# Attention stage: deeper pair pipeline, earlier q/k loads, and re-divided PSUM banks and score buffers

A Trainium2 kernel in raw Bass, reviewed for correctness before it was run.

## The reference

~~~python
import math
import jax, jax.numpy as jnp
from jax import lax
import numpy as np
D_MODEL = 1024
BATCH = 1
SEQ = 4096
DEPTH = 1
DEC_BATCH = 1
DEC_SEQ = 2048
PAST_LEN = 128
HEAD_DIM = 64
N_ATTN_HEADS = 12
D_ATTN = N_ATTN_HEADS * HEAD_DIM
N_FOURIER_GROUPS = 4
FOURIER_GROUP = 64
D_FOURIER = N_FOURIER_GROUPS * FOURIER_GROUP
D_MIX = D_ATTN + D_FOURIER
D_IN_PROJ = 4 * D_ATTN + 2 * D_FOURIER
PATTERNS = ((128, 1), (512, 4), (2048, 16))
BLOCK = 64
N_BUCKETS = 32
MAX_DISTANCE = 1024
RMS_EPS = 1e-6
NEG = -1e30
kernel_name = "hybrid_dilated_attn_fnet_encoder"
def rmsnorm(x, g):
    xf = x.astype(jnp.float32)
    y = xf * lax.rsqrt(jnp.mean(xf * xf, axis=-1, keepdims=True) + RMS_EPS) * g.astype(jnp.float32)
    return y.astype(x.dtype)
def t5_bucket(rel):
    half = N_BUCKETS // 2
    max_exact = half // 2
    ret = jnp.where(rel > 0, half, 0)
    n = jnp.abs(rel)
    nf = jnp.maximum(n, 1).astype(jnp.float32)
    large = max_exact + (jnp.log(nf / max_exact) / math.log(MAX_DISTANCE / max_exact)
                         * (half - max_exact)).astype(jnp.int32)
    large = jnp.minimum(large, half - 1)
    return ret + jnp.where(n < max_exact, n, large)
def dilated_window_attention(q, k, v, rel_bias, window, dil):
    B, S, H, Dh = q.shape
    half = window // (2 * dil)
    L = S // dil
    nb = -(-L // BLOCK)
    Lp = nb * BLOCK
    def to_residue(t):
        return t.reshape(B, L, dil, H, Dh).transpose(0, 2, 1, 3, 4)
    qr, kr, vr = to_residue(q), to_residue(k), to_residue(v)
    qb = jnp.pad(qr, ((0, 0), (0, 0), (0, Lp - L), (0, 0), (0, 0))).reshape(B, dil, nb, BLOCK, H, Dh)
    def key_blocks(t):
        tp = jnp.pad(t, ((0, 0), (0, 0), (BLOCK, Lp - L + BLOCK), (0, 0), (0, 0)))
        tp = tp.reshape(B, dil, nb + 2, BLOCK, H, Dh)
        return jnp.concatenate([tp[:, :, 0:nb], tp[:, :, 1:nb + 1], tp[:, :, 2:nb + 2]], axis=3)
    kb, vb = key_blocks(kr), key_blocks(vr)
    a = jnp.arange(BLOCK, dtype=jnp.int32)[:, None]
    c = jnp.arange(3 * BLOCK, dtype=jnp.int32)[None, :]
    rel = c - BLOCK - a
    band = jnp.abs(rel) <= half
    key_pos = jnp.arange(nb, dtype=jnp.int32)[:, None] * BLOCK + jnp.arange(3 * BLOCK, dtype=jnp.int32)[None, :] - BLOCK
    in_range = (key_pos >= 0) & (key_pos < L)
    mask = band[None] & in_range[:, None, :]
    bias = rel_bias[t5_bucket(rel * dil)].astype(jnp.float32).transpose(2, 0, 1)
    scale = 1.0 / math.sqrt(Dh)
    s = jnp.einsum('brnqhd,brnkhd->brnhqk', qb, kb, preferred_element_type=jnp.float32) * scale + bias
    s = jnp.where(mask[:, None], s, NEG)
    lse = jax.nn.logsumexp(s, axis=-1)
    p = jnp.exp(s - lse[..., None])
    o = jnp.einsum('brnhqk,brnkhd->brnqhd', p.astype(vb.dtype), vb, preferred_element_type=jnp.float32)
    o = o.reshape(B, dil, Lp, H, Dh)[:, :, :L].transpose(0, 2, 1, 3, 4).reshape(B, S, H, Dh)
    lse = lse.transpose(0, 1, 2, 4, 3).reshape(B, dil, Lp, H)[:, :, :L].transpose(0, 2, 1, 3).reshape(B, S, H)
    return o, lse
def encoder_layer(x, norm_g, w_in, q_g, k_g, rel_bias, w_four, w_out):
    B, S, _ = x.shape
    h = rmsnorm(x, norm_g)
    proj = h @ w_in
    q, k, v, g_attn, u, g_four = jnp.split(
        proj, [D_ATTN, 2 * D_ATTN, 3 * D_ATTN, 4 * D_ATTN, 4 * D_ATTN + D_FOURIER], axis=-1)
    q = rmsnorm(q.reshape(B, S, N_ATTN_HEADS, HEAD_DIM), q_g)
    k = rmsnorm(k.reshape(B, S, N_ATTN_HEADS, HEAD_DIM), k_g)
    v = v.reshape(B, S, N_ATTN_HEADS, HEAD_DIM)
    outs, lses = [], []
    for window, dil in PATTERNS:
        o, l = dilated_window_attention(q, k, v, rel_bias, window, dil)
        outs.append(o)
        lses.append(l)
    wts = jax.nn.softmax(jnp.stack(lses), axis=0)
    attn = jnp.einsum('pbsh,pbshd->bshd', wts, jnp.stack(outs))
    attn = attn.reshape(B, S, D_ATTN).astype(x.dtype) * jax.nn.silu(g_attn)
    uf = u.astype(jnp.float32).reshape(B, S, N_FOURIER_GROUPS, FOURIER_GROUP)
    mixed = jnp.fft.fftn(uf, axes=(1, 3), norm="ortho").real
    four = jnp.einsum('bsgc,gce->bsge', mixed.astype(x.dtype), w_four).reshape(B, S, D_FOURIER)
    four = four * jax.nn.silu(g_four)
    y = jnp.concatenate([attn, four], axis=-1) @ w_out
    return x + y
def setup_inputs(seed: int = 0) -> dict:
    key = jax.random.key(seed)
    ks = jax.random.split(key, 10)
    f32 = jnp.float32
    x_prompt = jax.random.normal(ks[0], (BATCH, SEQ, D_MODEL), f32)
    x_sample = jax.random.normal(ks[1], (DEC_BATCH, DEC_SEQ, D_MODEL), f32)
    norm_g = 1.0 + 0.01 * jax.random.normal(ks[2], (DEPTH, D_MODEL), f32)
    w_in = jax.random.normal(ks[3], (DEPTH, D_MODEL, D_IN_PROJ), f32) * D_MODEL ** -0.5
    q_norm_g = 1.0 + 0.01 * jax.random.normal(ks[4], (DEPTH, HEAD_DIM), f32)
    k_norm_g = 1.0 + 0.01 * jax.random.normal(ks[5], (DEPTH, HEAD_DIM), f32)
    rel_bias = 0.1 * jax.random.normal(ks[6], (N_BUCKETS, N_ATTN_HEADS), f32)
    w_four = jax.random.normal(ks[7], (DEPTH, N_FOURIER_GROUPS, FOURIER_GROUP, FOURIER_GROUP), f32) * FOURIER_GROUP ** -0.5
    w_out = jax.random.normal(ks[8], (DEPTH, D_MIX, D_MODEL), f32) * D_MIX ** -0.5
    return {"x_prompt": x_prompt, "x_sample": x_sample, "norm_g": norm_g, "w_in": w_in,
            "q_norm_g": q_norm_g, "k_norm_g": k_norm_g, "rel_bias": rel_bias,
            "w_four": w_four, "w_out": w_out}
def reference(x_prompt, x_sample, norm_g, w_in, q_norm_g, k_norm_g, rel_bias, w_four, w_out):
    y_prompt = x_prompt
    y_sample = x_sample
    for layer in range(DEPTH):
        y_prompt = encoder_layer(y_prompt, norm_g[layer], w_in[layer], q_norm_g[layer], k_norm_g[layer],
                                 rel_bias, w_four[layer], w_out[layer])
        y_sample = encoder_layer(y_sample, norm_g[layer], w_in[layer], q_norm_g[layer], k_norm_g[layer],
                                 rel_bias, w_four[layer], w_out[layer])
    return (y_prompt, y_sample)
_drawn_inputs = setup_inputs
def setup_inputs(seed=0):
    import zlib
    import numpy as np
    out = dict(_drawn_inputs(seed))
    spreads = {}
    factors = {'norm_g': 8.0, 'q_norm_g': 8.0, 'k_norm_g': 8.0, 'rel_bias': 8.0}
    for name, (base, spread) in spreads.items():
        noise = np.random.default_rng([zlib.crc32(name.encode()), seed]).standard_normal(out[name].shape)
        drawn = base * np.exp(spread * noise) if base else spread * noise
        out[name] = __import__('jax').numpy.asarray(drawn.astype(out[name].dtype))
    for name, factor in factors.items():
        out[name] = (out[name] * factor).astype(out[name].dtype)
    return out
~~~

## The kernel before

This version passed the check below.

Parts that the change does not touch are left out, as marked.

~~~python
import math
from contextlib import ExitStack
import numpy as np
import concourse.bass as bass
from concourse import mybir
from concourse.alu_op_type import AluOpType as ALU
F32 = mybir.dt.float32
F32R = mybir.dt.float32r
ACT = mybir.ActivationFunctionType
AX = mybir.AxisListType
P = 128
D = 1024
HD = 64
NH = 12
DA = NH * HD
NG = 4
DF = NG * HD
SEQS = (4096, 2048)
BASES = (0, 4096)
TOKENS = sum(SEQS)
TILES = TOKENS // P
KC = D // P
HALF = 2 * DA + DF
BANK = 512
BUCKETS = 32
MAX_DISTANCE = 1024
EPS = 1e-6
NEG = -1e30
DILS = (1, 4, 16)
REACH = 64
LINE = 384
VW = HD + 1
VROW = (NH + 1) * VW
OROW = NH * VW + NH
PAIRS = NH // 2
N2 = 64
def t5_bucket(rel):
    half = BUCKETS // 2
    exact = half // 2
# ... lines 40 to 44 left out
def constants():
    rel = np.arange(LINE) - (LINE // 2 - 1)
    onehot = np.zeros((BUCKETS + 1, len(DILS) * LINE), np.float32)
    for i, dil in enumerate(DILS):
        for j, r in enumerate(rel):
            row = t5_bucket(np.asarray(r * dil)) if abs(r) <= REACH else BUCKETS
            onehot[row, i * LINE + j] = 1.0 if abs(r) <= REACH else NEG
    a = 2 * np.pi * np.outer(np.arange(HD), np.arange(HD)) / HD
    two = np.eye(2)
# ... lines 54 to 65 left out
class Core:
    def __init__(self, nc, io):
        self.nc, self.io, self.keep = nc, io, ExitStack()
    def sb(self, stack, name, shape, dt=F32):
        return stack.enter_context(self.nc.sbuf_tensor(name, shape, dt))
    def ps(self, stack, name):
        return stack.enter_context(self.nc.psum_tensor(name, [P, BANK], F32))
    def sem(self, name):
        return self.keep.enter_context(self.nc.semaphore(name))
def build(nc, io):
    core = Core(nc, io)
    with core.keep:
# ... lines 78 to 83 left out
        core.dram = {k: nc.dram_tensor("scratch_" + k, s, F32, kind="Internal").ap() for k, s in scratch.items()}
# ... lines 85 to 94 left out
def setup(core):
# ... lines 96 to 98 left out
    with ExitStack() as st:
# ... lines 100 to 113 left out
        def _(sp):
            sp.dma_start(core.ident[:], io["c_ident"]).then_inc(loaded, 16)
            sp.dma_start(onehot[:], io["c_onehot"]).then_inc(loaded, 16)
            sp.dma_start(chan[:], io["c_chan"]).then_inc(loaded, 16)
            sp.wait_ge(cleared, 2)
            sp.dma_start(rel[0:BUCKETS, :], io["rel_bias"]).then_inc(loaded, 16)
            for g in range(NG):
                lo = HD * (g % 2)
                sp.dma_start(wf[lo:lo + HD, g // 2, lo:lo + HD], io["w_four"][g]).then_inc(loaded, 16)
            sp.wait_ge(line_out, 1)
            for i in range(len(DILS)):
                sp.dma_start(dram["line"][i], line[:, i * LINE:(i + 1) * LINE].rearrange("h (a j) -> h a j", a=1)
                             .broadcast_to([NH, P, LINE])).then_inc(stored, 16)
            sp.wait_ge(stored, 16 * len(DILS))
        @block.tensor
        def _(pe):
# ... lines 130 to 138 left out
        def _(dve):
            dve.wait_ge(mm_done, len(DILS) + 2 * 2)
            for i in range(len(DILS)):
                last = dve.tensor_copy(line[:, i * LINE:(i + 1) * LINE], ps_line[i][0:NH, 0:LINE])
# ... lines 143 to 145 left out
def project(core, half):
    nc, io, dram = core.nc, core.io, core.dram
    name = lambda n: f"p{half}_{n}"
    S = lambda n: core.sem(name(n))
# ... lines 150 to 172 left out
    X_LINKS, C_LINKS = 5, 6
    TILE_LINKS = X_LINKS + 3 * C_LINKS
# ... lines 175 to 182 left out
    with ExitStack() as st:
# ... lines 184 to 207 left out
        def _(pool):
            if half == 1:
                for i in range(2):
                    pool.memset(rows[i][:], 1.0).then_inc(ones_done, 1)
        @block.sync
        def _(sp):
            def load_x(t, s):
                if not early(t):
                    sp.wait_ge(h_done, t - 1)
                sp.dma_start(x[s][:], io["x"][bass.ds(t * P, P), :]).then_inc(x_in[s], 16)
            with nc.allow_non_contiguous_dma(reason="a gain per channel, 4 KiB in all"):
                sp.dma_start(gain[:], io["norm_g"].rearrange("(k p) -> p k", p=P)).then_inc(gain_in, 16)
            load_x(0, 0)
            w_rows = io["w_in"].rearrange("(k p) n -> p k n", p=P)
# ... lines 222 to 228 left out
            def step(t, s):
# ... lines 230 to 234 left out
                if half == 0:
                    sp.dma_start(dram["q"][to, :], rows[s][:, 0:DA]).then_inc(stored[s], 16)
                    sp.dma_start(dram["k"][to, :], rows[s][:, DA:2 * DA]).then_inc(stored[s], 16)
                    sp.dma_start(dram["ab"][to, :], ab[s][:]).then_inc(stored[s], 16)
                else:
                    sp.dma_start(dram["v"][to, :], rows[s][:]).then_inc(stored[s], 16)
                    sp.dma_start(dram["gate"][to, :], gate[s][:]).then_inc(stored[s], 16)
            tiles(sp, step)
            for s in range(2):
                sp.wait_ge(stored[s], 16 * n_stores * (TILES // 2))
        @block.tensor
        def _(pe):
            def turn(t, s):
                pe.wait_ge(h_done, t + 1)
                if not early(t):
# ... lines 250 to 292 left out
        def _(act):
# ... lines 294 to 298 left out
            def split(t, s):
                for j in range(2):
# ... lines 301 to 303 left out
                    for k in range(4):
                        ins = act.activation(h_hi[s][:, 4 * j + k, :], ps_t[2 * s + j][:, k * P:(k + 1) * P],
                                             ACT.Copy, scale=gain[:, 4 * j + k:4 * j + k + 1])
                    ins.then_inc(hi_done, 1)
            def head_squares(t, c):
                act.wait_ge(mm_done[c], t + 1)
                act.activation(squares[:], ps[c][:], ACT.Square).then_inc(sq_done, 1)
                act.wait_ge(mean_done, norm_c_nr(t, c))
                act.activation(root[:], mean[:], ACT.Sqrt).then_inc(root_done, 1)
            def values(t, s, c):
                if c == 0 and not early(t):
                    act.wait_ge(stored[s], slot_stores(t, s))
                n = 8 if c == 0 else 4
                act.activation(rows[s][:, 0:NH * VW].rearrange("p (h w) -> p h w", w=VW)[:, 8 * c:8 * c + n, 0:HD],
                               ps[c][:, 0:n * HD].rearrange("p (h w) -> p h w", w=HD),
                               ACT.Copy).then_inc(out_done[0] if c == 0 else v_tail_done, 1)
            def gate_exp(t, c):
                lo = 4 * HD if c == 1 else 0
                before = {3: 2, 1: 3, 2: 1}[c]
                if not (first(t) and c == 3):
                    act.wait_ge(out_done[before], t if c == 3 else t + 1)
                act.activation(expo[:, lo:width[c]], ps[c][:, lo:width[c]], ACT.Exp,
                               scale=-1.0).then_inc(expo_done, 1)
            def step(t, s):
                if not last(t):
# ... lines 329 to 341 left out
            def split_w(n):
                c, ks = units[n]
                act.wait_ge(w_in[n % 2], 16 * (n // 2 + 1))
                act.activation(w_hi[:, ks, c * BANK:c * BANK + width[c]], stage[n % 2][:, :, 0:width[c]],
                               ACT.Copy).then_inc(w_hi_done, 1)
            act.wait_ge(gain_in, 16)
            if half == 0:
# ... lines 349 to 358 left out
        def _(dve):
# ... lines 360 to 383 left out
            def split(t, s):
                for j in range(2):
                    dve.wait_ge(hi_done, t * 2 + j + 1)
                    for k in range(4):
                        kk = 4 * j + k
# ... lines 389 to 392 left out
            def slot_free(t, s):
                if not early(t):
                    dve.wait_ge(stored[s], slot_stores(t, s))
            def head_norm(t, s, c, links):
                dve.wait_ge(sq_done, norm_c_nr(t, c))
# ... lines 398 to 423 left out
            def step(t, s):
                links = t * TILE_LINKS + 2 * X_LINKS - (X_LINKS if last(t) else 0)
                if half == 0:
                    dve.wait_ge(mm_done[3], t + 1)
                    dve.tensor_copy(u[:], ps[3][:, 0:DF]).then_inc(u_done, 1)
                if not last(t):
                    split(t + 1, 1 - s)
                if half == 0:
                    for c in range(3):
# ... lines 433 to 436 left out
                        if c == 0:
                            dve.wait_ge(ut_done, t + 1)
                            dve.tensor_copy(ut[:], ps[3][:, DF:2 * DF]).then_inc(ut_copied, 1)
                        if c == 1:
                            dve.wait_ge(ab_done, t + 1)
                            dve.tensor_copy(ab[s][:], ps[3][:]).then_inc(out_done[3], 1)
                else:
                    for n, c in enumerate((3, 1, 2)):
# ... lines 445 to 459 left out
def fourier(core, name, seq, base):
    nc, io, dram = core.nc, core.io, core.dram
    S = lambda n: core.sem(f"four_{name}_{n}")
# ... lines 463 to 468 left out
    with ExitStack() as st:
# ... lines 470 to 483 left out
        def _(sp):
# ... lines 485 to 495 left out
            for b in range(2):
# ... lines 497 to 502 left out
                sp.dma_start(out[:, b * half_k:(b + 1) * half_k, :],
                             y.rearrange("p (k c) -> p k c", c=DF)[:, b * half_k:(b + 1) * half_k, :]).then_inc(stored, 16)
            sp.wait_ge(stored, 32)
        @block.tensor
        def _(pe):
            pe.wait_ge(table_in, 32)
            for i in range(groups):
                if i % per_piece == 0:
                    pe.wait_ge(z_in[i // per_piece], 32)
                if i >= 8:
                    pe.wait_ge(first_out, i - 7)
                pe.matmul(ps[i % 8][0:rows, :], first[:], z[:, i * BANK:(i + 1) * BANK],
                          start=True, stop=True).then_inc(first_done, 1)
            pe.wait_ge(first_out, groups)
            for i in range(pairs):
# ... lines 518 to 521 left out
                for j in range(2):
                    k1 = 2 * i + j
                    kk = k1 % half_k
                    ins = pe.matmul(ps[i % 8][0:N2, j * DF:(j + 1) * DF], second[:, k1 * N2:(k1 + 1) * N2],
                                    g2[:, kk * DF:(kk + 1) * DF], start=True, stop=True)
                ins.then_inc(second_done, 1)
        @block.vector
        def _(dve):
            for i in range(groups):
                dve.wait_ge(first_done, i + 1)
                dve.tensor_copy(g[:, i * BANK:(i + 1) * BANK], ps[i % 8][0:rows, :]).then_inc(first_out, 1)
            for i in range(pairs):
                dve.wait_ge(second_done, i + 1)
                dve.tensor_copy(y[:, i * BANK:(i + 1) * BANK], ps[i % 8][0:N2, :]).then_inc(second_out, 1)
class Group:
    def __init__(self, dil, n, start, lo, hi):
        self.dil, self.n, self.start, self.lo, self.w = dil, n, start, lo, hi - lo
        self.chunks = [min(P, self.w - at) for at in range(0, self.w, P)]
        self.loads = 1 + 2 * len(self.chunks)
class Place:
    def __init__(self, grp, i, s, base, before, following):
        self.grp, self.i, self.s, self.base, self.before, self.following = grp, i, s, base, before, following
        self.nr = i + base
    def pair(self, p_):
        return self.i * PAIRS + (self.base * PAIRS + p_)
    def ahead(self, p_):
        if p_ < PAIRS:
            return self, p_
        if not (isinstance(self.i, int) and self.i == self.grp.n - 1):
            return Place(self.grp, self.i + 1, 1 - self.s, self.base, self.before, self.following), p_ - PAIRS
        return self.following and (self.following, p_ - PAIRS)
def tile_groups():
    a, b = SEQS
    inner, head, tail, alone = (0, 256), (64, 256), (0, 192), (64, 192)
    lane = lambda i, d: i % d
    step = lambda i, d: i // d
    return [
        Group(1, 2, lambda i: i * a, *head),
        Group(1, 2, lambda i: i * b + (a - P), *tail),
        Group(1, a // P - 2, lambda i: i * P + P, *inner),
        Group(1, b // P - 2, lambda i: i * P + (a + P), *inner),
        Group(4, 4 * (a // P // 4 - 2), lambda i: step(i, 4) * (4 * P) + lane(i, 4) + 4 * P, *inner),
        Group(4, 4 * (b // P // 4 - 2), lambda i: step(i, 4) * (4 * P) + lane(i, 4) + (a + 4 * P), *inner),
        Group(4, 8, lambda i: step(i, 4) * a + lane(i, 4), *head),
        Group(4, 8, lambda i: step(i, 4) * b + lane(i, 4) + (a - 4 * P), *tail),
        Group(16, 16, lambda i: i, *head),
        Group(16, 16, lambda i: i + a // 2, *tail),
        Group(16, 16, lambda i: i + a, *alone),
    ]
def attention(core):
    nc, io, dram = core.nc, core.io, core.dram
    S = lambda n: core.sem("att_" + n)
    table_in, bias_in, gain_done, cleared = S("table_in"), [S(f"bias_in{i}") for i in range(3)], S("gain_done"), S("cleared")
    w_in, w_hi_done, w_lo_done = S("w_in"), S("w_hi_done"), S("w_lo_done")
    hi_done = S("hi_done")
    rows_in, stored = [S("rows_in0"), S("rows_in1")], [S("stored0"), S("stored1")]
    waited = S("waited")
    turned, qk_copied, scored, biased = S("turned"), S("qk_copied"), S("scored"), S("biased")
    exp_done, p_turned, p_copied, pv_done, o_copied = (S(n) for n in
                                                       ("exp_done", "p_turned", "p_copied", "pv_done", "o_copied"))
    with ExitStack() as st:
        sb = lambda n, shape, dt=F32: core.sb(st, "att_" + n, shape, dt)
        bias = sb("bias", [P, len(DILS), NH, 2 * P])
        gain_q, gain_k, gain = sb("gain_q", [P, 1]), sb("gain_k", [P, 1]), sb("gain", [P, 1])
        zeros = sb("zeros", [P, 2, P])
        q = [sb(f"q{i}", [P, DA]) for i in range(2)]
        k = [sb(f"k{i}", [P, 2, DA]) for i in range(2)]
        v = [sb(f"v{i}", [P, 2, VROW]) for i in range(2)]
        o = [sb(f"o{i}", [P, OROW]) for i in range(2)]
        stage = sb("stage", [P, KC, D])
        q_hi = [sb(f"q_hi{i}", [P, 2, P], F32R) for i in range(2)]
        q_lo = [sb(f"q_lo{i}", [P, 2, P], F32R) for i in range(2)]
        k_hi = [sb(f"k_hi{i}", [P, 2 * P], F32R) for i in range(2)]
        k_lo = [sb(f"k_lo{i}", [P, 2 * P], F32R) for i in range(2)]
        q_all = [sb(f"q_all{i}", [P, 2, P]) for i in range(2)]
        k_all = [sb(f"k_all{i}", [P, P]) for i in range(2)]
        s_b = [sb(f"s_b{i}", [P, 2, 2 * P]) for i in range(2)]
        p = [sb(f"p{i}", [P, 2, 2 * P]) for i in range(2)]
        p_t = [sb(f"p_t{i}", [P, 2, 2, P]) for i in range(2)]
        ps_t, ps_p = core.ps(st, "att_ps_t"), core.ps(st, "att_ps_p")
        ps_s = [[core.ps(st, f"att_ps_s{i}{j}") for j in range(2)] for i in range(2)]
        ps_o = [core.ps(st, f"att_ps_o{i}") for i in range(2)]
        block = st.enter_context(nc.Block())
        groups = tile_groups()
        split_at = [n for n in range(1, 9)]
        def runs(engine, prologue, tile, between=None):
            done, loads = 0, [0, 0]
            starts = []
            for grp in groups:
                starts.append((done, tuple(loads)))
                done += grp.n
                for s in range(2):
                    loads[s] += 16 * grp.loads * (grp.n // 2)
            prologue(Place(groups[0], 0, 0, 0, (0, 0), None))
            for n, grp in enumerate(groups):
                if between:
                    between(n)
                base, before = starts[n]
                following = Place(groups[n + 1], 0, 0, *starts[n + 1], None) if n + 1 < len(groups) else None
                half = grp.n // 2
                if half > 1:
                    with engine.Fori(0, half - 1) as it:
                        for s in range(2):
                            tile(Place(grp, it * 2 + s, s, base, before, following), True)
                for s in range(2):
                    tile(Place(grp, grp.n - 2 + s, s, base, before, following), False)
        def wait(engine, semaphore, count):
            if not isinstance(count, int) or count > 0:
                engine.wait_ge(semaphore, count)
        @block.sync
        def _(sp):
            sp.dma_start(gain_q[0:HD, :], io["q_norm_g"].rearrange("(p a) -> p a", a=1)).then_inc(table_in, 16)
            sp.dma_start(gain_q[HD:P, :], io["q_norm_g"].rearrange("(p a) -> p a", a=1)).then_inc(table_in, 16)
            sp.dma_start(gain_k[0:HD, :], io["k_norm_g"].rearrange("(p a) -> p a", a=1)).then_inc(table_in, 16)
            sp.dma_start(gain_k[HD:P, :], io["k_norm_g"].rearrange("(p a) -> p a", a=1)).then_inc(table_in, 16)
            def load(at, i, s):
                grp, row = at.grp, at.grp.start(i)
                wait(sp, pv_done, i * PAIRS + PAIRS * (at.base - 1))
                sp.dma_start(q[s][:], dram["q"][bass.ds(row, P, grp.dil), :]).then_inc(rows_in[s], 16)
                for j, n in enumerate(grp.chunks):
                    key = row + (grp.lo - REACH + j * P) * grp.dil
                    sp.dma_start(k[s][0:n, j, :], dram["k"][bass.ds(key, n, grp.dil), :]).then_inc(rows_in[s], 16)
                    sp.dma_start(v[s][0:n, j, :], dram["v"][bass.ds(key, n, grp.dil), :]).then_inc(rows_in[s], 16)
            def prologue(at):
                load(at, 0, 0)
                load(at, 1, 1)
                for i in range(len(DILS)):
                    src = bass.AP(dram["line"].tensor, i * NH * P * LINE + LINE // 2 - 1 - REACH,
                                  [[LINE - 1, P], [P * LINE, NH], [1, 2 * P]])
                    sp.dma_start(bias[:, i, :, :], src).then_inc(bias_in[i], 16)
                for k_ in range(KC):
                    sp.dma_start(stage[:, k_, :], io["w_out"][k_ * P:(k_ + 1) * P, :]).then_inc(w_in, 16)
            def tile(at, more):
                if more:
                    load(at, at.i + 2, at.s)
                elif at.following:
                    load(at.following, at.s, at.s)
                wait(sp, o_copied, at.i * 2 + 2 * (at.base + 1))
                wait(sp, biased, at.i * NH + NH * (at.base + 1))
                sp.dma_start(dram["o"][DILS.index(at.grp.dil), bass.ds(at.grp.start(at.i), P, at.grp.dil), :],
                             o[at.s][:]).then_inc(stored[at.s], 16)
            runs(sp, prologue, tile)
            for s in range(2):
                sp.wait_ge(stored[s], 16 * len(DILS) * TILES // 2)
        @block.gpsimd
        def _(pool):
            pool.memset(zeros[:], 0.0).then_inc(cleared, 1)
            for i in range(2):
                pool.memset(q_all[i][:], 0.0).then_inc(cleared, 1)
        @block.tensor
        def _(pe):
            def turn(at, p_):
                grp, s, g = at.grp, at.s, at.pair(p_)
                if p_ == 0:
                    pe.wait_ge(rows_in[s], (at.i - s) * (8 * grp.loads) + (16 * grp.loads + at.before[s]))
                wait(pe, qk_copied, g)
                cols = slice(p_ * P, (p_ + 1) * P)
                to = 0
                for j, n in enumerate(grp.chunks):
                    pe.transpose(ps_t[:, to:to + n], k[s][0:n, j, cols], core.ident[0:n, 0:n])
                    to += n
                pe.transpose(ps_t[:, 2 * P:3 * P], q[s][:, cols], core.ident[:]).then_inc(turned, 1)
            def score(at, p_):
                w, g, b = at.grp.w, at.pair(p_), p_ % 2
                pe.wait_ge(qk_copied, g + 1)
                for e in range(2):
                    wait(pe, biased, g * 2 + (e - 3))
                    to = ps_s[b][e][:, 0:w]
                    if w == P:
                        ins = pe.matmul(to, q_all[b][:, e, :], k_all[b][:], start=True, stop=True)
                    else:
                        for n, (x, y) in enumerate(((q_hi, k_hi), (q_hi, k_lo), (q_lo, k_hi))):
                            ins = pe.matmul(to, x[b][:, e, :], y[b][:, 0:w], start=(n == 0), stop=(n == 2))
                    ins.then_inc(scored, 1)
            def turn_p(at, p_):
                g = at.pair(p_)
                wait(pe, p_copied, g)
                for e in range(2):
                    pe.wait_ge(exp_done, g * 2 + (e + 1))
                    for j, n in enumerate(at.grp.chunks):
                        ins = pe.transpose(ps_p[0:n, (2 * e + j) * P:(2 * e + j + 1) * P],
                                           p[p_ % 2][:, e, j * P:j * P + n], core.ident[:])
                ins.then_inc(p_turned, 1)
            def weigh(at, p_):
                chunks = at.grp.chunks
                pe.wait_ge(p_copied, at.pair(p_) + 1)
                b = p_ // 3
                if p_ % 3 == 0:
                    wait(pe, o_copied, at.nr * 2 + (b - 1))
                for e in range(2):
                    col = (2 * p_ + e) * VW
                    to = col - b * 6 * VW
                    for j, n in enumerate(chunks):
                        ins = pe.matmul(ps_o[b][:, to:to + 2 * VW], p_t[p_ % 2][0:n, e, j, :],
                                        v[at.s][0:n, j, col:col + 2 * VW], start=(j == 0), stop=(j == len(chunks) - 1))
                ins.then_inc(pv_done, 1)
            def prologue(at):
                turn(at, 0)
                turn(at, 1)
                score(at, 0)
            def tile(at, more):
                for p_ in range(PAIRS):
                    turn_p(at, p_)
                    if at.ahead(p_ + 2):
                        turn(*at.ahead(p_ + 2))
                    if at.ahead(p_ + 1):
                        score(*at.ahead(p_ + 1))
                    weigh(at, p_)
            runs(pe, prologue, tile)
        @block.scalar
        def _(act):
            def upper(at, p_):
                w, g = at.grp.w, at.pair(p_)
                act.wait_ge(turned, g + 1)
                wait(act, scored, g * 2 - 2)
                to = k_all[p_ % 2][:] if w == P else k_hi[p_ % 2][:, 0:w]
                act.activation(to, ps_t[:, 0:w], ACT.Copy, scale=gain[:])
                for e in range(2):
                    rows = slice(HD * e, HD * (e + 1))
                    ins = act.activation((q_all if w == P else q_hi)[p_ % 2][rows, e, :], ps_t[rows, 2 * P:3 * P], ACT.Copy)
                ins.then_inc(qk_copied if w == P else hi_done, 1)
            def exponent(at, p_):
                for e in range(2):
                    head = NH * VW + 2 * p_ + e
                    act.wait_ge(biased, at.pair(p_) * 2 + (e + 1))
                    if e == 0:
                        wait(act, p_turned, at.pair(p_) - 1)
                    act.activation(p[p_ % 2][:, e, 0:at.grp.w], s_b[p_ % 2][:, e, 0:at.grp.w], ACT.Exp,
                                   bias=o[at.s][:, head:head + 1], scale=-1.0).then_inc(exp_done, 1)
            def copy_p(at, p_):
                g, chunks = at.pair(p_), at.grp.chunks
                act.wait_ge(p_turned, g + 1)
                wait(act, pv_done, g - 1)
                src = ps_p[:].rearrange("p (e j q) -> p e j q", e=2, j=2)
                if chunks == [P, P]:
                    act.activation(p_t[p_ % 2][:], src, ACT.Copy).then_inc(p_copied, 1)
                else:
                    for j, n in enumerate(chunks):
                        ins = act.activation(p_t[p_ % 2][0:n, :, j, :], src[0:n, :, j, :], ACT.Copy)
                    ins.then_inc(p_copied, 1)
            def prologue(at):
                act.wait_ge(gain_done, 1)
                act.wait_ge(cleared, 7)
                upper(at, 0)
                upper(at, 1)
                exponent(at, 0)
            def tile(at, more):
                for p_ in range(PAIRS):
                    copy_p(at, p_)
                    if at.ahead(p_ + 2):
                        upper(*at.ahead(p_ + 2))
                    if at.ahead(p_ + 1):
                        exponent(*at.ahead(p_ + 1))
            def split_w(n):
                if n in split_at:
                    k_ = split_at.index(n)
                    act.wait_ge(w_in, 16 * KC)
                    act.activation(core.w_out_hi[:, k_, :], stage[:, k_, :], ACT.Copy).then_inc(w_hi_done, 1)
            runs(act, prologue, tile, split_w)
        @block.vector
        def _(dve):
            dve.wait_ge(table_in, 16 * 4)
            dve.tensor_scalar(gain[:], gain_q[:], gain_k[:], 1.0 / math.sqrt(HD), ALU.mult,
                              ALU.mult).then_inc(gain_done, 1)
            dve.wait_ge(gain_done, 1)
            dve.wait_ge(cleared, 3)
            for part in q_hi + q_lo:
                dve.tensor_copy(part[:], zeros[:]).then_inc(cleared, 1)
            dve.wait_ge(cleared, 7)
            def lower(at, p_):
                w, b = at.grp.w, p_ % 2
                if w == P:
                    return
                dve.wait_ge(hi_done, at.pair(p_) + 1)
                for e in range(2):
                    rows = slice(HD * e, HD * (e + 1))
                    dve.tensor_tensor(q_lo[b][rows, e, :], ps_t[rows, 2 * P:3 * P],
                                      q_hi[b][rows, e, :].bitcast(F32), ALU.subtract)
                dve.scalar_tensor_tensor(k_lo[b][:, 0:w], ps_t[:, 0:w], gain[:], k_hi[b][:, 0:w].bitcast(F32),
                                         ALU.mult, ALU.subtract).then_inc(qk_copied, 1)
            def add_bias(at, p_):
                grp, s, b = at.grp, at.s, p_ % 2
                if p_ == 0 and not (isinstance(at.nr, int) and at.nr < 2):
                    dve.wait_ge(stored[s], (at.nr - s) * 8)
                for e in range(2):
                    head = 2 * p_ + e
                    dve.wait_ge(scored, at.pair(p_) * 2 + (e + 1))
                    wait(dve, exp_done, at.pair(p_) * 2 + (e - 3))
                    dve.sem_inc(waited, 1)
                    dve.tensor_tensor_reduce(s_b[b][:, e, 0:grp.w], ps_s[b][e][:, 0:grp.w],
                                             bias[:, DILS.index(grp.dil), head, grp.lo:grp.lo + grp.w], -1.0, -3 * NEG,
                                             ALU.add, ALU.min, o[s][:, NH * VW + head:NH * VW + head + 1]).then_inc(biased, 1)
            def copy_o(at, p_):
                b = p_ // 3
                dve.wait_ge(pv_done, at.pair(p_) + 1)
                dve.tensor_copy(o[at.s][:, b * 6 * VW:(b + 1) * 6 * VW], ps_o[b][:, 0:6 * VW]).then_inc(o_copied, 1)
            def prologue(at):
                lower(at, 0)
                lower(at, 1)
                for i in range(len(DILS)):
                    dve.wait_ge(bias_in[i], 16)
                add_bias(at, 0)
            def tile(at, more):
                for p_ in range(PAIRS):
                    if at.ahead(p_ + 1):
                        add_bias(*at.ahead(p_ + 1))
                    if at.ahead(p_ + 2):
                        lower(*at.ahead(p_ + 2))
                    if p_ % 3 == 2:
                        copy_o(at, p_)
            def split_w(n):
                if n in split_at:
                    k_ = split_at.index(n)
                    dve.wait_ge(w_hi_done, k_ + 1)
                    dve.tensor_tensor(core.w_out_lo[:, k_, :], stage[:, k_, :], core.w_out_hi[:, k_, :].bitcast(F32),
                                      ALU.subtract).then_inc(w_lo_done, 1)
            runs(dve, prologue, tile, split_w)
def combine(core):
    nc, io, dram = core.nc, core.io, core.dram
    S = lambda n: core.sem("out_" + n)
    rows_in, x_in, mix_done = [S("rows_in0"), S("rows_in1")], [S("x_in0"), S("x_in1")], S("mix_done")
    shift_done, exp_done, share_done, acc_done = S("shift_done"), S("exp_done"), S("share_done"), S("acc_done")
    t_done, hi_done, lo_done = S("t_done"), S("hi_done"), S("lo_done")
    mm_done, y_done, chain, stored = S("mm_done"), S("y_done"), S("chain"), [S("stored0"), S("stored1")]
    n_d = len(DILS)
    LOADS = n_d + 2
    LINKS = 11
# ... lines 849 to 852 left out
    def tiles(engine, step):
# ... lines 854 to 858 left out
        for t in range(TILES - 4, TILES):
            step(t, t % 2)
    with ExitStack() as st:
        sb = lambda n, shape, dt=F32: core.sb(st, "out_" + n, shape, dt)
        w_hi, w_lo = core.w_out_hi, core.w_out_lo
        o = [sb(f"o{i}", [P, n_d, OROW]) for i in range(2)]
# ... lines 865 to 873 left out
        y = [sb(f"y{i}", [P, D]) for i in range(2)]
        ps_t = [core.ps(st, f"out_ps_t{i}") for i in range(4)]
        ps_y = [core.ps(st, f"out_ps_y{i}") for i in range(4)]
        block = st.enter_context(nc.Block())
        @block.sync
        def _(sp):
            def load_rows(t, s):
# ... lines 881 to 883 left out
                for i in range(n_d):
                    sp.dma_start(o[s][:, i, :], dram["o"][i, at, :]).then_inc(rows_in[s], 16)
                sp.dma_start(gate[s][:], dram["gate"][at, :]).then_inc(rows_in[s], 16)
                sp.dma_start(four[s][:], dram["four"][at, :]).then_inc(rows_in[s], 16)
            def load_x(t, s):
                sp.dma_start(x[s][:], io["x"][bass.ds(t * P, P), :]).then_inc(x_in[s], 16)
            load_rows(0, 0)
            load_rows(1, 1)
# ... lines 892 to 894 left out
            def step(t, s):
                if not (isinstance(t, int) and t + 3 >= TILES):
                    load_rows(t + 3, 1 - s)
                sp.wait_ge(y_done, t * 2 + 2)
                sp.dma_start(io["y"][bass.ds(t * P, P), :], y[s][:]).then_inc(stored[s], 16)
                if not late(t):
                    load_x(t + 2, s)
            tiles(sp, step)
            for s in range(2):
                sp.wait_ge(stored[s], 16 * TILES // 2)
        @block.tensor
        def _(pe):
            def turn(t, s):
                pe.wait_ge(mix_done, t + 1)
                if not early(t):
# ... lines 910 to 930 left out
        def _(act):
            def weights(t):
                act.wait_ge(shift_done, t + 1)
                act.activation(weight[:], shift[:], ACT.Exp).then_inc(exp_done, 1)
            def first_term(t, s):
                act.wait_ge(share_done, t + 1)
# ... lines 937 to 940 left out
            def split(t, s):
                for j in range(2):
# ... lines 943 to 945 left out
                    ins = act.activation(m_hi[s][:, 4 * j:4 * j + 4, :],
                                         ps_t[2 * s + j][:].rearrange("p (k c) -> p k c", k=4), ACT.Copy)
                    ins.then_inc(hi_done, 1)
            def step(t, s):
                if not late(t):
# ... lines 951 to 961 left out
        def _(dve):
            def mixed(t, s):
                links = t * LINKS
                at = [0]
                def link(ins):
                    at[0] += 1
                    ins.then_inc(chain, 1)
                    dve.wait_ge(chain, links + at[0])
                dve.wait_ge(rows_in[s], (t - s) * (8 * LOADS) + 16 * LOADS)
                low = o[s][:, :, NH * VW:]
                heads = o[s][:, :, 0:NH * VW].rearrange("p i (h w) -> p i h w", w=VW)
                link(dve.tensor_tensor(least[:, 0, :], low[:, 0, :], low[:, 1, :], ALU.min))
                link(dve.tensor_tensor(least[:, 0, :], least[:, 0, :], low[:, 2, :], ALU.min))
                dve.tensor_tensor(shift[:], least[:, 0:1, :].broadcast_to([P, n_d, NH]), low,
                                  ALU.subtract).then_inc(shift_done, 1)
                dve.wait_ge(exp_done, t + 1)
                link(dve.tensor_tensor(part[:], weight[:], heads[:, :, :, HD], ALU.mult))
                link(dve.tensor_tensor(total[:], part[:, 0, :], part[:, 1, :], ALU.add))
# ... lines 980 to 996 left out
            def split(t, s):
                for j in range(2):
                    dve.wait_ge(hi_done, t * 2 + j + 1)
                    dve.tensor_tensor(m_lo[s][:, 4 * j:4 * j + 4, :],
                                      ps_t[2 * s + j][:].rearrange("p (k c) -> p k c", k=4),
                                      m_hi[s][:, 4 * j:4 * j + 4, :].bitcast(F32), ALU.subtract).then_inc(lo_done, 1)
            def add_x(t, s, c):
                dve.wait_ge(mm_done, t * 2 + (c + 1))
                if c == 0:
                    if not early(t):
                        dve.wait_ge(stored[s], (t - s) * 8)
                    dve.wait_ge(x_in[s], (t - s) * 8 + 16)
                cols = slice(c * BANK, (c + 1) * BANK)
                dve.tensor_tensor(y[s][:, cols], ps_y[2 * s + c][:], x[s][:, cols], ALU.add).then_inc(y_done, 1)
            def step(t, s):
                if not late(t):
# ... lines 1013 to 1021 left out
def kernel(x_prompt, x_sample, norm_g, w_in, q_norm_g, k_norm_g, rel_bias, w_four, w_out):
# ... lines 1023 to 1030 left out
    io = {k: nc.dram_tensor(k, a.shape, mybir.dt.from_np(a.dtype), kind="ExternalInput").ap()
          for k, a in arrays.items()}
    io["y"] = nc.dram_tensor("y", (TOKENS, D), F32, kind="ExternalOutput").ap()
# ... lines 1034 to 1037 left out
~~~

## The change

The change lengthens the software pipeline over head pairs in the attention stage. Transposes now run five pairs ahead, scores and bias four, the exponent two and the transpose of the probabilities one, so that each engine waits less on the others. To make room, the transposed q/k get two PSUM banks, the scores rotate through three banks by head, and the biased scores get three SBUF buffers. The row loads are split into `qk_in` and `v_in`, so q and k can be refilled once the transposes are over, before the weighted sum has finished with v. All increments of `qk_copied` move to the vector engine.

~~~diff
--- before.py
+++ after.py
@@ -26,8 +26,9 @@
 MAX_DISTANCE = 1024
 EPS = 1e-6
 NEG = -1e30
 DILS = (1, 4, 16)
+TURN, SCORE, EXP, TURN_P = 5, 4, 2, 1
 REACH = 64
 LINE = 384
 VW = HD + 1
 VROW = (NH + 1) * VW
@@ -536,9 +537,8 @@
 class Group:
     def __init__(self, dil, n, start, lo, hi):
         self.dil, self.n, self.start, self.lo, self.w = dil, n, start, lo, hi - lo
         self.chunks = [min(P, self.w - at) for at in range(0, self.w, P)]
-        self.loads = 1 + 2 * len(self.chunks)
 class Place:
     def __init__(self, grp, i, s, base, before, following):
         self.grp, self.i, self.s, self.base, self.before, self.following = grp, i, s, base, before, following
         self.nr = i + base
@@ -573,9 +573,9 @@
     S = lambda n: core.sem("att_" + n)
     table_in, bias_in, gain_done, cleared = S("table_in"), [S(f"bias_in{i}") for i in range(3)], S("gain_done"), S("cleared")
     w_in, w_hi_done, w_lo_done = S("w_in"), S("w_hi_done"), S("w_lo_done")
     hi_done = S("hi_done")
-    rows_in, stored = [S("rows_in0"), S("rows_in1")], [S("stored0"), S("stored1")]
+    qk_in, v_in, stored = ([S(f"{n}{i}") for i in range(2)] for n in ("qk_in", "v_in", "stored"))
     waited = S("waited")
     turned, qk_copied, scored, biased = S("turned"), S("qk_copied"), S("scored"), S("biased")
     exp_done, p_turned, p_copied, pv_done, o_copied = (S(n) for n in
                                                        ("exp_done", "p_turned", "p_copied", "pv_done", "o_copied"))
@@ -594,13 +594,13 @@
         k_hi = [sb(f"k_hi{i}", [P, 2 * P], F32R) for i in range(2)]
         k_lo = [sb(f"k_lo{i}", [P, 2 * P], F32R) for i in range(2)]
         q_all = [sb(f"q_all{i}", [P, 2, P]) for i in range(2)]
         k_all = [sb(f"k_all{i}", [P, P]) for i in range(2)]
-        s_b = [sb(f"s_b{i}", [P, 2, 2 * P]) for i in range(2)]
+        s_b = [sb(f"s_b{i}", [P, 2, 2 * P]) for i in range(3)]
         p = [sb(f"p{i}", [P, 2, 2 * P]) for i in range(2)]
         p_t = [sb(f"p_t{i}", [P, 2, 2, P]) for i in range(2)]
-        ps_t, ps_p = core.ps(st, "att_ps_t"), core.ps(st, "att_ps_p")
-        ps_s = [[core.ps(st, f"att_ps_s{i}{j}") for j in range(2)] for i in range(2)]
+        ps_t, ps_p = [core.ps(st, f"att_ps_t{i}") for i in range(2)], core.ps(st, "att_ps_p")
+        ps_s = [core.ps(st, f"att_ps_s{i}") for i in range(3)]
         ps_o = [core.ps(st, f"att_ps_o{i}") for i in range(2)]
         block = st.enter_context(nc.Block())
         groups = tile_groups()
         split_at = [n for n in range(1, 9)]
@@ -610,9 +610,9 @@
             for grp in groups:
                 starts.append((done, tuple(loads)))
                 done += grp.n
                 for s in range(2):
-                    loads[s] += 16 * grp.loads * (grp.n // 2)
+                    loads[s] += 16 * len(grp.chunks) * (grp.n // 2)
             prologue(Place(groups[0], 0, 0, 0, (0, 0), None))
             for n, grp in enumerate(groups):
                 if between:
                     between(n)
@@ -635,14 +635,17 @@
             sp.dma_start(gain_k[0:HD, :], io["k_norm_g"].rearrange("(p a) -> p a", a=1)).then_inc(table_in, 16)
             sp.dma_start(gain_k[HD:P, :], io["k_norm_g"].rearrange("(p a) -> p a", a=1)).then_inc(table_in, 16)
             def load(at, i, s):
                 grp, row = at.grp, at.grp.start(i)
-                wait(sp, pv_done, i * PAIRS + PAIRS * (at.base - 1))
-                sp.dma_start(q[s][:], dram["q"][bass.ds(row, P, grp.dil), :]).then_inc(rows_in[s], 16)
+                wait(sp, turned, i * PAIRS + PAIRS * (at.base - 1))
+                sp.dma_start(q[s][:], dram["q"][bass.ds(row, P, grp.dil), :]).then_inc(qk_in[s], 16)
                 for j, n in enumerate(grp.chunks):
                     key = row + (grp.lo - REACH + j * P) * grp.dil
-                    sp.dma_start(k[s][0:n, j, :], dram["k"][bass.ds(key, n, grp.dil), :]).then_inc(rows_in[s], 16)
-                    sp.dma_start(v[s][0:n, j, :], dram["v"][bass.ds(key, n, grp.dil), :]).then_inc(rows_in[s], 16)
+                    sp.dma_start(k[s][0:n, j, :], dram["k"][bass.ds(key, n, grp.dil), :]).then_inc(qk_in[s], 16)
+                wait(sp, pv_done, i * PAIRS + PAIRS * (at.base - 1))
+                for j, n in enumerate(grp.chunks):
+                    key = row + (grp.lo - REACH + j * P) * grp.dil
+                    sp.dma_start(v[s][0:n, j, :], dram["v"][bass.ds(key, n, grp.dil), :]).then_inc(v_in[s], 16)
             def prologue(at):
                 load(at, 0, 0)
                 load(at, 1, 1)
                 for i in range(len(DILS)):
@@ -672,22 +675,23 @@
         def _(pe):
             def turn(at, p_):
                 grp, s, g = at.grp, at.s, at.pair(p_)
                 if p_ == 0:
-                    pe.wait_ge(rows_in[s], (at.i - s) * (8 * grp.loads) + (16 * grp.loads + at.before[s]))
-                wait(pe, qk_copied, g)
+                    pe.wait_ge(qk_in[s], (at.i - s) * (8 * len(grp.chunks) + 8)
+                               + (16 * len(grp.chunks) + 16 + at.before[s] + 8 * at.base))
+                wait(pe, qk_copied, g - 1)
                 cols = slice(p_ * P, (p_ + 1) * P)
                 to = 0
                 for j, n in enumerate(grp.chunks):
-                    pe.transpose(ps_t[:, to:to + n], k[s][0:n, j, cols], core.ident[0:n, 0:n])
+                    pe.transpose(ps_t[p_ % 2][:, to:to + n], k[s][0:n, j, cols], core.ident[0:n, 0:n])
                     to += n
-                pe.transpose(ps_t[:, 2 * P:3 * P], q[s][:, cols], core.ident[:]).then_inc(turned, 1)
+                pe.transpose(ps_t[p_ % 2][:, 2 * P:3 * P], q[s][:, cols], core.ident[:]).then_inc(turned, 1)
             def score(at, p_):
                 w, g, b = at.grp.w, at.pair(p_), p_ % 2
                 pe.wait_ge(qk_copied, g + 1)
                 for e in range(2):
-                    wait(pe, biased, g * 2 + (e - 3))
-                    to = ps_s[b][e][:, 0:w]
+                    wait(pe, biased, g * 2 + (e - 2))
+                    to = ps_s[(2 * p_ + e) % 3][:, 0:w]
                     if w == P:
                         ins = pe.matmul(to, q_all[b][:, e, :], k_all[b][:], start=True, stop=True)
                     else:
                         for n, (x, y) in enumerate(((q_hi, k_hi), (q_hi, k_lo), (q_lo, k_hi))):
@@ -705,8 +709,10 @@
             def weigh(at, p_):
                 chunks = at.grp.chunks
                 pe.wait_ge(p_copied, at.pair(p_) + 1)
                 b = p_ // 3
+                if p_ == 0:
+                    pe.wait_ge(v_in[at.s], (at.i - at.s) * (8 * len(chunks)) + (16 * len(chunks) + at.before[at.s]))
                 if p_ % 3 == 0:
                     wait(pe, o_copied, at.nr * 2 + (b - 1))
                 for e in range(2):
                     col = (2 * p_ + e) * VW
@@ -716,17 +722,20 @@
                                         v[at.s][0:n, j, col:col + 2 * VW], start=(j == 0), stop=(j == len(chunks) - 1))
                 ins.then_inc(pv_done, 1)
             def prologue(at):
                 turn(at, 0)
-                turn(at, 1)
-                score(at, 0)
+                for p_ in range(1, TURN):
+                    turn(at, p_)
+                    score(at, p_ - 1)
+                turn_p(at, 0)
             def tile(at, more):
                 for p_ in range(PAIRS):
-                    turn_p(at, p_)
-                    if at.ahead(p_ + 2):
-                        turn(*at.ahead(p_ + 2))
-                    if at.ahead(p_ + 1):
-                        score(*at.ahead(p_ + 1))
+                    if at.ahead(p_ + TURN_P):
+                        turn_p(*at.ahead(p_ + TURN_P))
+                    if at.ahead(p_ + TURN):
+                        turn(*at.ahead(p_ + TURN))
+                    if at.ahead(p_ + SCORE):
+                        score(*at.ahead(p_ + SCORE))
                     weigh(at, p_)
             runs(pe, prologue, tile)
         @block.scalar
         def _(act):
@@ -734,20 +743,20 @@
                 w, g = at.grp.w, at.pair(p_)
                 act.wait_ge(turned, g + 1)
                 wait(act, scored, g * 2 - 2)
                 to = k_all[p_ % 2][:] if w == P else k_hi[p_ % 2][:, 0:w]
-                act.activation(to, ps_t[:, 0:w], ACT.Copy, scale=gain[:])
+                act.activation(to, ps_t[p_ % 2][:, 0:w], ACT.Copy, scale=gain[:])
                 for e in range(2):
                     rows = slice(HD * e, HD * (e + 1))
-                    ins = act.activation((q_all if w == P else q_hi)[p_ % 2][rows, e, :], ps_t[rows, 2 * P:3 * P], ACT.Copy)
-                ins.then_inc(qk_copied if w == P else hi_done, 1)
+                    ins = act.activation((q_all if w == P else q_hi)[p_ % 2][rows, e, :], ps_t[p_ % 2][rows, 2 * P:3 * P], ACT.Copy)
+                ins.then_inc(hi_done, 1)
             def exponent(at, p_):
                 for e in range(2):
                     head = NH * VW + 2 * p_ + e
                     act.wait_ge(biased, at.pair(p_) * 2 + (e + 1))
                     if e == 0:
                         wait(act, p_turned, at.pair(p_) - 1)
-                    act.activation(p[p_ % 2][:, e, 0:at.grp.w], s_b[p_ % 2][:, e, 0:at.grp.w], ACT.Exp,
+                    act.activation(p[p_ % 2][:, e, 0:at.grp.w], s_b[p_ % 3][:, e, 0:at.grp.w], ACT.Exp,
                                    bias=o[at.s][:, head:head + 1], scale=-1.0).then_inc(exp_done, 1)
             def copy_p(at, p_):
                 g, chunks = at.pair(p_), at.grp.chunks
                 act.wait_ge(p_turned, g + 1)
@@ -761,18 +770,21 @@
                     ins.then_inc(p_copied, 1)
             def prologue(at):
                 act.wait_ge(gain_done, 1)
                 act.wait_ge(cleared, 7)
-                upper(at, 0)
-                upper(at, 1)
-                exponent(at, 0)
+                for p_ in range(TURN):
+                    upper(at, p_)
+                    if p_ >= TURN - EXP:
+                        exponent(at, p_ - TURN + EXP)
+                copy_p(at, 0)
             def tile(at, more):
                 for p_ in range(PAIRS):
-                    copy_p(at, p_)
-                    if at.ahead(p_ + 2):
-                        upper(*at.ahead(p_ + 2))
-                    if at.ahead(p_ + 1):
-                        exponent(*at.ahead(p_ + 1))
+                    if at.ahead(p_ + EXP):
+                        exponent(*at.ahead(p_ + EXP))
+                    if at.ahead(p_ + TURN):
+                        upper(*at.ahead(p_ + TURN))
+                    if at.ahead(p_ + TURN_P):
+                        copy_p(*at.ahead(p_ + TURN_P))
             def split_w(n):
                 if n in split_at:
                     k_ = split_at.index(n)
                     act.wait_ge(w_in, 16 * KC)
@@ -789,45 +801,48 @@
                 dve.tensor_copy(part[:], zeros[:]).then_inc(cleared, 1)
             dve.wait_ge(cleared, 7)
             def lower(at, p_):
                 w, b = at.grp.w, p_ % 2
+                dve.wait_ge(hi_done, at.pair(p_) + 1)
                 if w == P:
+                    dve.sem_inc(qk_copied, 1)
                     return
-                dve.wait_ge(hi_done, at.pair(p_) + 1)
                 for e in range(2):
                     rows = slice(HD * e, HD * (e + 1))
-                    dve.tensor_tensor(q_lo[b][rows, e, :], ps_t[rows, 2 * P:3 * P],
+                    dve.tensor_tensor(q_lo[b][rows, e, :], ps_t[p_ % 2][rows, 2 * P:3 * P],
                                       q_hi[b][rows, e, :].bitcast(F32), ALU.subtract)
-                dve.scalar_tensor_tensor(k_lo[b][:, 0:w], ps_t[:, 0:w], gain[:], k_hi[b][:, 0:w].bitcast(F32),
+                dve.scalar_tensor_tensor(k_lo[b][:, 0:w], ps_t[p_ % 2][:, 0:w], gain[:], k_hi[b][:, 0:w].bitcast(F32),
                                          ALU.mult, ALU.subtract).then_inc(qk_copied, 1)
             def add_bias(at, p_):
                 grp, s, b = at.grp, at.s, p_ % 2
                 if p_ == 0 and not (isinstance(at.nr, int) and at.nr < 2):
                     dve.wait_ge(stored[s], (at.nr - s) * 8)
                 for e in range(2):
                     head = 2 * p_ + e
                     dve.wait_ge(scored, at.pair(p_) * 2 + (e + 1))
-                    wait(dve, exp_done, at.pair(p_) * 2 + (e - 3))
+                    wait(dve, exp_done, at.pair(p_) * 2 + (e - 5))
                     dve.sem_inc(waited, 1)
-                    dve.tensor_tensor_reduce(s_b[b][:, e, 0:grp.w], ps_s[b][e][:, 0:grp.w],
+                    dve.tensor_tensor_reduce(s_b[p_ % 3][:, e, 0:grp.w], ps_s[head % 3][:, 0:grp.w],
                                              bias[:, DILS.index(grp.dil), head, grp.lo:grp.lo + grp.w], -1.0, -3 * NEG,
                                              ALU.add, ALU.min, o[s][:, NH * VW + head:NH * VW + head + 1]).then_inc(biased, 1)
             def copy_o(at, p_):
                 b = p_ // 3
                 dve.wait_ge(pv_done, at.pair(p_) + 1)
                 dve.tensor_copy(o[at.s][:, b * 6 * VW:(b + 1) * 6 * VW], ps_o[b][:, 0:6 * VW]).then_inc(o_copied, 1)
             def prologue(at):
                 lower(at, 0)
-                lower(at, 1)
-                for i in range(len(DILS)):
+                dve.wait_ge(bias_in[0], 16)
+                for p_ in range(1, TURN):
+                    lower(at, p_)
+                    add_bias(at, p_ - 1)
+                for i in range(1, len(DILS)):
                     dve.wait_ge(bias_in[i], 16)
-                add_bias(at, 0)
             def tile(at, more):
                 for p_ in range(PAIRS):
-                    if at.ahead(p_ + 1):
-                        add_bias(*at.ahead(p_ + 1))
-                    if at.ahead(p_ + 2):
-                        lower(*at.ahead(p_ + 2))
+                    if at.ahead(p_ + TURN):
+                        lower(*at.ahead(p_ + TURN))
+                    if at.ahead(p_ + SCORE):
+                        add_bias(*at.ahead(p_ + SCORE))
                     if p_ % 3 == 2:
                         copy_o(at, p_)
             def split_w(n):
                 if n in split_at:
~~~

## The check

The check is the build for the chip, then a run in the instruction-level simulator with its race detector on. The run must end, and the outputs must be finite and agree with the reference within bounds. The ways it can end:

A. it passes
B. a data race: two accesses to the same memory (SBUF, PSUM or DRAM) that nothing orders, a PSUM bank conflict among them
C. a semaphore race: a wait that different increments can meet, or an increment or clear that is not ordered with a wait and can change what the wait sees
D. deadlock or hang: instructions wait on each other for ever, whether the build finds the cycle, the simulator stops, or the run times out
E. NaN or inf turns up in an output or on the way
F. wrong values: finite, but they differ from the reference by more than the check allows
G. a read of memory that was never written or still holds another tile's data, or an access out of bounds
H. the build refuses the kernel: no space, an operand or instruction that the hardware rules do not allow, or a check of the builder such as low-precision accumulation
I. the chip stops the program with an error

## The review, before the run

Notation: g is the global pair number and h = 2g+e the global head. A tile has 6 pairs and 12 heads, so `p_ % 2`, `p_ % 3` and `(2 * p_ + e) % 3` keep their rotation across tiles.

**PSUM.** The banks are 2 `ps_t` + 1 `ps_p` + 3 `ps_s` + 2 `ps_o` = 8, which fits.
- `ps_t[g%2]`: `wait(pe, qk_copied, g - 1)` means pair g-2 has been consumed. `lower` reads the bank only after `hi_done`, so ACT and DVE do not meet in it.
- `ps_s[h%3]`: the last user was head h-3. `wait(pe, biased, g * 2 + (e - 2))` asks for h-2 increments, which is exact.
- `ps_p` and `ps_o` keep their old waits, and those waits do not depend on the lead.

**SBUF reuse.**
- `s_b[g%3][:, e]` was last used by head h-6. The wait for `exp_done` at 2g+e-5 = h-5 is exact.
- `q_hi`/`k_hi`: `upper` waits for `scored` at 2g-2, so score(g-2) is over. That score waited for `lower(g-2)`.
- `q_lo`/`k_lo` inherit this order through `hi_done`.
- `p`: `p_turned` >= g-1. `p_t`: `pv_done` >= g-1. Both are right.
- `o[s]`: bias for the next tile starts at p_=2 and waits for the store of the tile two earlier in that slot. SP can issue that store without needing anything from the current DVE step.
- The extra `s_b` costs 2 KiB. The visible attention tiles come to about 132 KB before the change. If the two output-weight halves are 32 KiB each, the total after it is about 200 KB, under the 208 KiB that the Trainium skill's SBUF page gives as usable.

**Load counts.**
- Every group has an even n, so 8*base is exactly the 16 per earlier tile of the slot for q.
- The first `qk_in` wait is 16*2+16 = 48, for one q and two k loads.
- A later trip adds (i-s)*(8*chunks+8), which is right. `v_in` has the same form without q.
- Refilling q/k for tile nr waits for `turned` >= 6(nr-1), and v waits for the same count of `pv_done`. No later load can therefore satisfy an earlier wait.

**Deadlock.** The steps are:
- PE: turn_p(g+1), turn(g+5), score(g+4), weigh(g).
- ACT: exponent(g+2), upper(g+5), copy_p(g+1).
- DVE: lower(g+5), add_bias(g+4), copy_o(g).

PE needs ACT and DVE only from step g-1 or earlier: copy_p(g), exponent(g+1), lower(g+4), add_bias(g+3). ACT needs PE at step g and DVE at step g-2. DVE needs PE and ACT at step g. There is no cycle.

The prologues cover turn and upper 0..4, score and bias 0..3, exponent 0..1, and turn_p and copy_p 0. Each meets its loop without a gap. score(3) needs add_bias(2), which DVE reaches before lower(4). At the tail `ahead` returns None alike on all engines. `bias_in[0]` suffices for the prologue, because group 0 has dilation 1.

**Least trusted place.** `dve.sem_inc(qk_copied, 1)` in `lower` serves the last group, where w = 128. Let its first pair be G.
- Pair G-1 increments `qk_copied` when its `scalar_tensor_tensor` completes. Pair G increments it by a bare semaphore instruction.
- `hi_done` >= G+1 proves only score(G-2) and lower(G-2), because turn(G) now waits for G-1. No semaphore proves that lower(G-1) has completed.
- The skill's PSUM page says a sequencer increment may pass an engine instruction still in flight. A strict detector could object at score(G-1) or turn(G+1).
- In time the order holds. Between upper(G-1) and upper(G), ACT runs a copy_p and two exponents, while lower(G-1) is three short DVE operations. Both increments also come from one engine in program order, which is better than the ACT/DVE mix that the old placement would now give.

**Numerics and initialisation.** The arithmetic is unchanged. `s_b` is read only over 0:w, which was written. The zero halves of `q_lo` and `q_all` are still set before use.

A 0.70, B 0.06, C 0.14, D 0.03, E 0.01, F 0.02, G 0.01, H 0.03, I 0.00

Forecast: A

## The result

The version failed with a semaphore race.

~~~text
SemaphoreRace: DVE (I-21984) increments semaphore 217:att_qk_copied from 768 to 769 and is not ordered after PE (I-12354)'s wait for it >= 768, which can be met by DVE (I-21974) (incremented it to 768) and also by this update: on hardware the wait may pass after either.
~~~

## The repair

A later version passed the same check. Against the failing version:

~~~diff
--- before.py
+++ after.py
@@ -739,19 +739,19 @@
             runs(pe, prologue, tile)
         @block.scalar
         def _(act):
             def upper(at, p_):
                 w, g = at.grp.w, at.pair(p_)
                 act.wait_ge(turned, g + 1)
                 wait(act, scored, g * 2 - 2)
                 to = k_all[p_ % 2][:] if w == P else k_hi[p_ % 2][:, 0:w]
                 act.activation(to, ps_t[p_ % 2][:, 0:w], ACT.Copy, scale=gain[:])
-                for e in range(2):
+                for e in range(1 if w == P else 2):
                     rows = slice(HD * e, HD * (e + 1))
                     ins = act.activation((q_all if w == P else q_hi)[p_ % 2][rows, e, :], ps_t[p_ % 2][rows, 2 * P:3 * P], ACT.Copy)
                 ins.then_inc(hi_done, 1)
             def exponent(at, p_):
                 for e in range(2):
                     head = NH * VW + 2 * p_ + e
                     act.wait_ge(biased, at.pair(p_) * 2 + (e + 1))
                     if e == 0:
                         wait(act, p_turned, at.pair(p_) - 1)
@@ -798,19 +798,19 @@
             dve.wait_ge(gain_done, 1)
             dve.wait_ge(cleared, 3)
             for part in q_hi + q_lo:
                 dve.tensor_copy(part[:], zeros[:]).then_inc(cleared, 1)
             dve.wait_ge(cleared, 7)
             def lower(at, p_):
                 w, b = at.grp.w, p_ % 2
                 dve.wait_ge(hi_done, at.pair(p_) + 1)
                 if w == P:
-                    dve.sem_inc(qk_copied, 1)
+                    dve.tensor_copy(q_all[b][HD:P, 1, :], ps_t[b][HD:P, 2 * P:3 * P]).then_inc(qk_copied, 1)
                     return
                 for e in range(2):
                     rows = slice(HD * e, HD * (e + 1))
                     dve.tensor_tensor(q_lo[b][rows, e, :], ps_t[p_ % 2][rows, 2 * P:3 * P],
                                       q_hi[b][rows, e, :].bitcast(F32), ALU.subtract)
                 dve.scalar_tensor_tensor(k_lo[b][:, 0:w], ps_t[p_ % 2][:, 0:w], gain[:], k_hi[b][:, 0:w].bitcast(F32),
                                          ALU.mult, ALU.subtract).then_inc(qk_copied, 1)
             def add_bias(at, p_):
                 grp, s, b = at.grp, at.s, p_ % 2
~~~

## Which parts matter

Each of these was run through the same check:

- only the part of the repair at lines 748 to 748 (from `for e in range(2):`) of the failing version: failed with a semaphore race, as before
- only the part of the repair at lines 807 to 807 (from `dve.sem_inc(qk_copied, 1)`) of the failing version: passed the check

## Why

The fault is the bare increment in `lower`, together with the wait in `turn` that became looser by one pair:

`dve.sem_inc(qk_copied, 1)`
`wait(pe, qk_copied, g - 1)`

**Where it strikes.** The groups before the last hold 2+2+30+14+24+8+8+8+16+16 = 128 tiles, or 768 pairs. The last group, `alone`, is the only one with w = 128. Each pair adds one to `qk_copied`. So the step from 767 to 768 is pair 767, made by the completion of its `scalar_tensor_tensor`. The step from 768 to 769 is pair 768, the first to use the bare `sem_inc`. Those are the values in the message.

**Order of events.** At step 763, PE issues turn(768) and then score(767).
1. turn(768) waits only for `qk_copied` >= 767. score(767) waits for >= 768.
2. After turn(768), `upper(768)` may run. It waits for `turned` >= 769 and `scored` >= 1534, which is the end of score(766). It then raises `hi_done` to 769.
3. That frees DVE's wait in `lower(768)`, and the bare increment follows. Nothing in this chain requires lower(767) to have completed or PE to have passed score(767)'s wait.
4. In DVE's program, lower(767) and add_bias(766) come before that increment. A `sem_inc` carries no engine work, so it need not wait for them to finish. The count can reach 768 by the bare increment while lower(767) is still in flight.

The wait for 768 can thus be met by either update, as the tool says. turn(769) also waits for 768. The message does not show which of the two is I-12354.

**Why earlier pairs pass.** There too, turn(g) precedes score(g-1) and waits only for g-1, so the next increment is not ordered after PE's wait. Both increments then belong to DVE engine instructions, and the later one does not complete first.

In the version before the change, turn(768) waited for 768. The first increment by another engine therefore always came after a PE wait for that value.

**The repair.** The part at line 807 alone passed. It hangs the increment on a `tensor_copy` on DVE:

`dve.tensor_copy(q_all[b][HD:P, 1, :], ps_t[b][HD:P, 2 * P:3 * P]).then_inc(qk_copied, 1)`

The count now rises when an engine instruction completes, behind lower(767) on the same in-order engine. This is a cure, because 768 can no longer be reached without lower(767). PE's looser wait stays as it was and passes.

The part at line 748 alone failed as before, since the bare increment remained. That line only stops ACT from copying the half that DVE now copies. With line 807 alone, both engines write that half with the same values, in the order set by `hi_done`. With line 748 alone, nothing would copy that half of `q_all` at all; the race was reported first, so any wrong values from this were not seen.

Restoring `wait(pe, qk_copied, g)` might also order the boundary, at the cost of the second `ps_t` bank's overlap; not run.

## On a chip

It could do harm: the Trainium skill's PSUM page says a sequencer-only instruction can raise a semaphore while an earlier engine instruction is still in flight, so score(767) could read a `k_lo` not yet fully written. The work ACT does between upper(767) and upper(768) makes this unlikely in time, and no chip run is shown.

## The review in hindsight

The review found the right line, the right boundary and both candidate waits, then chose A, with C at 0.14. Its facts were correct: "No semaphore proves that lower(G-1) has completed."

The step that went wrong is "In time the order holds." A race detector asks for an ordering edge, and the length of ACT's work between two `upper` calls is not one.

The second comfort, "Both increments also come from one engine in program order", is true but gives no order under the rule it had just cited. On DVE's in-order queue, program order covers the completion increments of two engine instructions. It does not cover an engine instruction followed by a bare increment.

The code settled it before any run: no wait or drain proves lower(767) complete before the bare increment to 769, and the latest PE work that the waits prove before that increment is turn(768), through `hi_done` >= 769, and turn(768) is ahead of score(767) on PE.

## What to carry to other kernels

When an increment moves from an engine instruction to a bare semaphore instruction, look for the boundary where the two kinds meet on one semaphore. Check whether any wait proves the last engine instruction complete before the first bare increment. Here, attaching the increment to real work on the same in-order engine passed the check. When a wait is relaxed by one to allow more overlap, check what else it ordered. An estimate of durations does not close a missing edge.
